# A change to a kernel

A Trainium2 kernel in raw Bass. Each change is traced through the code before it is run; then its result is given, and at the end why.

## The inputs

From the reference program:

~~~python
D_MODEL = 1024
BATCH = 1
SEQ = 1024
DEPTH = 4
N_MIXERS = 3
BLOCK_Q = 128
EPS = 1e-6
GLA_HEADS = 4
GLA_KEY_DIM = D_MODEL // 2
GLA_VAL_DIM = D_MODEL
GLA_DK = GLA_KEY_DIM // GLA_HEADS
GLA_DV = GLA_VAL_DIM // GLA_HEADS
GLA_GATE_RANK = 16
GLA_GATE_NORMALIZER = 16.0
GLA_CHUNK = 64
GLA_IN = 2 * GLA_KEY_DIM + 2 * GLA_VAL_DIM + GLA_GATE_RANK
MLA_HEADS = 16
MLA_Q_RANK = 256
MLA_KV_RANK = 128
MLA_NOPE = 128
MLA_ROPE = 64
MLA_V = 128
MLA_WIDTH = MLA_HEADS * MLA_V
MLA_IN = MLA_Q_RANK + MLA_KV_RANK + MLA_ROPE + MLA_WIDTH
ROPE_THETA = 10000.0
SB_HEADS = 16
SB_HEAD_DIM = 64
SB_WIDTH = SB_HEADS * SB_HEAD_DIM
SB_IN = 4 * SB_WIDTH
N_GLA_LAYERS = (DEPTH + 2) // 3
N_MLA_LAYERS = (DEPTH + 1) // 3
N_SB_LAYERS = DEPTH // 3
kernel_name = "interleaved_gla_mla_stickbreaking_trunk"
_drawn_inputs = setup_inputs
def setup_inputs(seed: int = 0) -> dict:
    key = jax.random.key(seed)
    ks = jax.random.split(key, 20)
    def w(k, shape, fan_in):
        return jax.random.normal(k, shape, jnp.float32) * (fan_in ** -0.5)
    def gain(k, shape):
        return 1.0 + 0.01 * jax.random.normal(k, shape, jnp.float32)
    nA, nB, nC = N_GLA_LAYERS, N_MLA_LAYERS, N_SB_LAYERS
    return {
        "x": jax.random.normal(ks[0], (BATCH, SEQ, D_MODEL), jnp.float32),
        "norm_g": gain(ks[1], (DEPTH, D_MODEL)),
        "final_g": gain(ks[2], (D_MODEL,)),
        "gla_w_in": w(ks[3], (nA, D_MODEL, GLA_IN), D_MODEL),
        "gla_w_gate2": w(ks[4], (nA, GLA_GATE_RANK, GLA_KEY_DIM), GLA_GATE_RANK),
        "gla_b_gate": 0.1 * jax.random.normal(ks[5], (nA, GLA_KEY_DIM), jnp.float32),
        "gla_norm_g": gain(ks[6], (nA, GLA_DV)),
        "gla_w_out": w(ks[7], (nA, GLA_VAL_DIM, D_MODEL), GLA_VAL_DIM),
        "mla_w_in": w(ks[8], (nB, D_MODEL, MLA_IN), D_MODEL),
        "mla_q_norm_g": gain(ks[9], (nB, MLA_Q_RANK)),
        "mla_kv_norm_g": gain(ks[10], (nB, MLA_KV_RANK)),
        "mla_w_uq": w(ks[11], (nB, MLA_Q_RANK, MLA_HEADS * (MLA_NOPE + MLA_ROPE)), MLA_Q_RANK),
        "mla_w_ukv": w(ks[12], (nB, MLA_KV_RANK, MLA_HEADS * (MLA_NOPE + MLA_V)), MLA_KV_RANK),
        "mla_w_out": w(ks[13], (nB, MLA_WIDTH, D_MODEL), MLA_WIDTH),
        "sb_w_in": w(ks[14], (nC, D_MODEL, SB_IN), D_MODEL),
        "sb_w_out": w(ks[15], (nC, SB_WIDTH, D_MODEL), SB_WIDTH),
    }
def setup_inputs(seed=0):
    import zlib
    import numpy as np
    out = dict(_drawn_inputs(seed))
    spreads = {}
    factors = {'norm_g': 2.99,
     'final_g': 5.568,
     'gla_norm_g': 6.571,
     'mla_q_norm_g': 8.0,
     'mla_kv_norm_g': 8.0}
    for name, (base, spread) in spreads.items():
        noise = np.random.default_rng([zlib.crc32(name.encode()), seed]).standard_normal(out[name].shape)
        drawn = base * np.exp(spread * noise) if base else spread * noise
        out[name] = __import__('jax').numpy.asarray(drawn.astype(out[name].dtype))
    for name, factor in factors.items():
        out[name] = (out[name] * factor).astype(out[name].dtype)
    return out
~~~

## The kernel

This version passes the check below. Parts that the changes do not touch are left out, as marked.

~~~python
from contextlib import ExitStack
import concourse.bass as bass
from concourse import mybir
from concourse.alu_op_type import AluOpType as ALU
ACT = mybir.ActivationFunctionType
F32 = mybir.dt.float32
F16 = mybir.dt.float16
AX_X = mybir.AxisListType.X
P = 128
D = 1024
KD = D // P
T = 1024
HALF = 512
TT = T // P
EPS = 1e-6
W_SCALE = 64.0
INV_W = 1.0 / W_SCALE
EXP_LN_TABLE = 6
GLA_HEADS, GLA_DK, GLA_DV, GLA_RANK = 4, 128, 256, 16
GLA_NORMALIZER = 16.0
GLA_SUB = 32
MLA_HEADS, MLA_NOPE, MLA_ROPE, MLA_V = 16, 128, 64, 128
MLA_QR, MLA_KVR = 256, 128
SB_HEADS, SB_DIM = 16, 64
def weave(main, filler, cost):
    total_weight = sum(item[1] for item in main if item[0] == "gap")
    total_cost = sum(cost(item) for item in filler)
    out, k, weight, spent = [], 0, 0, 0
    for item in main:
        if item[0] != "gap":
            out.append(item)
            continue
        weight += item[1]
        while k < len(filler) and (spent * total_weight < weight * total_cost):
            out.append(filler[k])
            spent += cost(filler[k])
            k += 1
    return out + filler[k:]
# ... lines 39 to 53 left out
class Layer:
# ... lines 55 to 61 left out
        self.units = []
        self.items = []
# ... lines 64 to 66 left out
        sem, sb = self.sem, self.sb
# ... lines 68 to 71 left out
    def sem(self, name):
        s = self.ctx.enter_context(self.nc.semaphore(f"{self.tag}_{name}"))
        self.sems.append(s)
        return s
# ... lines 76 to 83 left out
    def first(self, slabs, kinds, banks):
# ... lines 85 to 97 left out
    def cut(self, items, names):
        out = []
        for it in items:
            if it[0] == "u" and self.units[it[1]][0] in names:
                self.is_cut.add(it[1])
                out += [("part", it[1], i) for i in range(self.PARTS - 1)]
            out.append(it)
        return out
    def open_early(self, items, units):
        out, rest, done = [], [], 0
        for it in items:
            early = it[0] != "u" and done < units
# ... lines 110 to 116 left out
    def finish_items(self, items):
        where = {it[1]: i for i, it in enumerate(items) if it[0] == "w"}
        moved = {}
        first = {}
        last = {}
        for i, it in enumerate(items):
# ... lines 123 to 136 left out
        for i, it in enumerate(items):
# ... lines 138 to 140 left out
        self.items = out
# ... lines 142 to 152 left out
    def wait_unit(self, eng, n):
        eng.wait_ge(self.acc_free[self.units[n][3]], self.turn[n])
# ... lines 155 to 163 left out
    def pe_feature_major(self, pe, n, part, act_hi, act_lo, blocks, half, width=P, col=0, stride=P):
# ... lines 165 to 168 left out
        last = len(blocks) - 1
# ... lines 170 to 177 left out
    def pe_token_major(self, pe, n, part, act_hi, act_lo, blocks, half, col=0, stride=P):
        _, _, s, b = self.units[n]
        wh, wl = self.split_of(s)
        last = len(blocks) - 1
# ... lines 182 to 191 left out
class Gate:
    def __init__(self, layer, taker="act"):
        L = self.layer = layer
# ... lines 195 to 200 left out
    def number(self, n):
        self.order.append(n)
    def act(self, act, n, out):
        L, i = self.layer, self.order.index(n)
# ... lines 205 to 215 left out
        L, i = self.layer, self.order.index(n)
# ... lines 217 to 228 left out
    def wait_done(self, eng, n):
        eng.wait_ge(self.done, self.order.index(n) + 1)
# ... lines 231 to 250 left out
class Handover:
# ... lines 252 to 255 left out
        self.rows = [net.ssum[:, self.half(c)] for c in range(2)]
# ... lines 257 to 264 left out
    REST = [("gu", 0, 1)] + [("nk", 1, k) for k in range(KD)] + [("gu", 1, 0), ("gu", 1, 1), ("gu", 2, 0), ("gu", 2, 1),
                                                              ("gu", 3, 0), ("gu", 3, 1), ("gl", 3), ("gl", 4)]
    END = [("gw", 1), ("gu", 0, 0), ("gw", 2), ("ns", 1)] + REST
    def placed(self, items, units):
        out = []
        for it in items:
            out.append(it)
            if it[0] == "u" and units[it[1]][0] == "x":
                k, c, final = units[it[1]][1][:3]
# ... lines 274 to 282 left out
    def pe(self, pe, kind, *a):
        net = self.net
        if kind == "ns":
# ... lines 286 to 289 left out
            pe.matmul(self.bank(c), net.ones[:], self.rows[c], start=True, stop=True).then_inc(self.total, 1)
# ... lines 291 to 373 left out
class FinalNorm:
# ... lines 375 to 377 left out
    END = [("ns", 1)] + [("nk", 1, k) for k in range(KD)]
# ... lines 379 to 411 left out
    def sync(self, sp, kind, *a):
        if kind == "nk":
            c, k = a
            sp.wait_ge(self.y_ready, c * KD + k + 1)
            sp.dma_start(self.out[k * P:(k + 1) * P, self.half(c)], self.y[c][k]).then_inc(self.stored, 16)
            if (c, k) == (1, KD - 1):
                sp.wait_ge(self.stored, 16 * 2 * KD)
class Residual:
    def __init__(self, layer, sq, pool_half=None, rows=None):
        L = self.layer = layer
        self.rows = rows or [layer.net.ssum[:, c * HALF:(c + 1) * HALF] for c in range(2)]
        self.sq, self.pool_half = sq, pool_half
# ... lines 424 to 426 left out
        L = self.layer
# ... lines 428 to 432 left out
    def act(self, act, n):
        L = self.layer
        _, (k, c, final, *_), _, b = L.units[n]
        if not final or c == self.pool_half:
            return
        act.wait_ge(L.acc_free[b], L.turn[n])
        if k == 0:
            out = self.rows[c]
        else:
            out = self.sq[k % 2][:]
# ... lines 443 to 451 left out
    def pool(self, pool, n):
        L = self.layer
        _, (k, c, final, *_), _, b = L.units[n]
        if not final:
            return
        s = self.rows[c]
        if c == self.pool_half:
            x = L.net.xT[:, k, c * HALF:(c + 1) * HALF]
            L.wait_unit(pool, n)
            pool.tensor_tensor(s if k == 0 else self.sq[k % 2], x, x, ALU.mult).then_inc(self.pool_sq_ready, 1)
# ... lines 462 to 468 left out
        pool.tensor_tensor(s, s, self.sq[k % 2][:], ALU.add).then_inc(self.sum_ready, 1)
class Split:
# ... lines 471 to 474 left out
    def number(self, n):
        self.order.append(n)
    def act(self, act, n, hi, scale, src=None):
        L = self.layer
        L.wait_acc(act, n + 1)
        act.activation(hi, L.bank(L.units[n][3]) if src is None else src, ACT.Copy,
                       scale=scale).then_inc(self.hi_ready, 1)
    def dve(self, dve, n, hi, lo, scale, src=None):
        L = self.layer
        b = L.units[n][3]
        dve.wait_ge(self.hi_ready, self.order.index(n) + 1)
        dve.scalar_tensor_tensor(out=lo, in0=L.bank(b) if src is None else src, scalar=scale, in1=hi,
                                 op0=ALU.mult, op1=ALU.subtract).then_inc(L.acc_free[b], 1)
def run_engines(nc, layer, program):
# ... lines 489 to 491 left out
    with nc.Block() as block:
        @block.sync
        def _(sp):
            for item in layer.items:
                owner(item).sync(sp, *item)
# ... lines 497 to 512 left out
def clear_semaphores(nc, sems):
    numbers = sorted(s.num for s in sems)
    first = 0
    for i in range(1, len(numbers) + 1):
        if i == len(numbers) or numbers[i] != numbers[i - 1] + 1:
            nc.gpsimd.sem_clear(range(numbers[first], numbers[i - 1] + 1))
            first = i
    nc.all_engine_barrier()
class StickBreaking:
# ... lines 522 to 524 left out
    OPENED = 3
# ... lines 526 to 530 left out
    def coming(cls, w_in, gain):
        slabs = [(w_in[sec * cls.PAIRS], 1024) for sec in range(4)] + [(w_in[1], 1024)]
        return Coming(gain, slabs, [(b, 0, P, name == "v", b) for b, name in enumerate("qkv")] + [(0, 1, P, False, 5)])
    def __init__(self, nc, net, tag, w_in, w_out, after):
        self.nc, self.net = nc, net
        with ExitStack() as ctx:
# ... lines 537 to 555 left out
            self.consts = sem("consts")
            self.gate = Gate(L, "dve")
            self.split = Split(L)
            self.resid = Residual(L, [self.sg[:, 0, 0:HALF], self.sg[:, 0, HALF:T]], pool_half=0)
            halves = [[t[:, c, :] for c in range(2)] for t in (self.zc[1], self.zc[2], self.zc[3], self.Lf[0])]
# ... lines 561 to 566 stand in the diff
            self.L_ready = sem("L_ready")
            self.Lh_ready = sem("Lh_ready")
            self.Ll_ready = sem("Ll_ready")
            self.s_ready = sem("s_ready")
            self.arg_ready = sem("arg_ready")
# ... lines 572 to 578 left out
            self.unit = {}
            self.build_items(w_in, w_out)
# ... lines 581 to 584 left out
        L = self.L
        L.wait_acc(act, L.last_unit_of[len(L.slabs) - L.NSPLIT + i])
    def first_items(self, w_in):
        L = self.L
        names = "qkv"
# ... lines 590 to 604 stand in the diff
            sec = "qkvg".index(name)
            for it in L.slab(w_in[sec * self.PAIRS + p], 1024, [(name, (p, c)) for c in range(2)], [5, 6, 7]):
                out.append(it)
                if it[0] != "u":
                    continue
# ... lines 610 to 612 left out
                self.unit[name, p, L.units[n][1][1]] = n
                if name == "g":
                    self.gate.number(n)
                    out.append(("gz", n))
                    later = [("g2", n)]
                else:
                    self.split.number(n)
            if name in "qk":
                out.append(("stack", name, p))
# ... lines 622 to 624 left out
    def attention(self, p):
        steps = []
        total = self.PAIRS * len(self.STEPS)
        for i in range(len(self.STEPS)):
            s = p * len(self.STEPS) + i
            out = [("lh", s + 1)] if s + 1 < total else []
            out.append(("t", s))
            if s + 1 < total:
                out.append(("ll", s + 1))
            out += [("gap", 1), ("c", s), ("a", s)]
            if s + 2 < total:
                out.append(("z", s + 2))
            out.append(("gap", 1))
            if s >= 1:
                out.append(("pv", s - 1))
            steps.append(out)
# ... lines 641 to 647 stand in the diff
        for p in range(self.PAIRS):
            for i, step in enumerate(self.attention(p)):
                if i == self.SHIFT:
                    items += weave(main, filler, lambda it: it[0] in ("u", "part"))
                    filler = L.cut(self.projections(p + 1, w_in), ("q", "k", "v", "g")) if p < final else []
                    main = []
                if p == final and i == self.OUT_FROM:
# ... lines 655 to 657 left out
                    filler, out = L.open_early(L.cut(out, ("x",)), self.OPENED)
                    items += main
                if p == final and i == self.HALF_DONE:
                    items += weave(main, filler, lambda it: it[0] == "part")
                    filler, main = out, []
                if p == final and i == self.OUT_FROM:
                    main = []
                main += step
        last = []
        for k in range(KD):
            last += L.slab(w_out[k], 1024, [("x", (k, 1, True))], self.out_banks(k, 1))
        first, last = L.open_early(L.cut(last, ("x",)), 1)
        second, last = L.open_early(last, 1)
        items += weave(main, filler, lambda it: it[0] in ("u", "part"))
        items += first + [("pv", self.PAIRS * len(self.STEPS) - 1)] + second + last
        L.finish_items(self.handover.placed(self.place_products(items), L.units))
    def place_products(self, items):
        out, waiting = [], []
        for item in items:
# ... lines 677 to 680 left out
            if item[0] == "ll":
# ... lines 682 to 685 left out
        assert not waiting
        return out
    def where(self, s):
        p, i = divmod(s, len(self.STEPS))
# ... lines 690 to 695 stand in the diff
    def pe(self, pe, kind, *a):
        L, net = self.L, self.net
        if kind in ("u", "part"):
            n, part = (*a, L.PARTS - 1)[:2]
# ... lines 700 to 709 left out
            if name == "v":
                L.pe_token_major(pe, n, part, net.h_hi, net.h_lo, range(KD), c)
            else:
                L.pe_feature_major(pe, n, part, net.h_hi, net.h_lo, range(KD), c)
# ... lines 714 to 725 stand in the diff
                k = self.k_hl[:, p % 2, h, j * P:(j + 1) * P]
                q = slice(g * HALF + off, (g + 1) * HALF)
                pe.matmul(out, k, self.q_hh[:, p % 2, h, q], start=True, stop=False)
                if j >= 4 * g:
# ... lines 730 to 732 left out
        elif kind == "t":
            s, = a
            _, first, _, _, _, off = self.where(s)
# ... lines 736 to 738 left out
            else:
                L.wait_unit(pe, self.unit["v", 0, 0])
            for h in range(2):
                out = L.bank(2 + h)[:, off:HALF]
                pe.matmul(out, self.from_here[:], self.Lh[s % 2][:, h, off:HALF], start=first, stop=False,
# ... lines 744 to 747 left out
        elif kind == "c":
            s, = a
            _, _, last, _, _, off = self.where(s)
            if last:
# ... lines 752 to 758 left out
        elif kind == "pv":
            s, = a
            p, first, last, _, j, off = self.where(s)
            pe.wait_ge(self.al_ready, s + 1)
            if first:
                for c in range(2):
                    L.wait_unit(pe, self.unit["v", p, c])
                if self.halves_before(s) >= 1:
                    pe.wait_ge(self.yt_ready, self.halves_before(s))
            for h in range(2):
                out = L.bank(4)[h * SB_DIM:(h + 1) * SB_DIM, off:HALF]
                vh = self.v_hi[:, p % 2, j, h * SB_DIM:(h + 1) * SB_DIM]
                vl = self.v_lo[:, p % 2, j, h * SB_DIM:(h + 1) * SB_DIM]
                ah, al = self.ah[s % 2][:, h, off:HALF], self.al[s % 2][:, h, off:HALF]
                pe.matmul(out, vh, ah, start=first, stop=False, skip_group_check=True)
                pe.matmul(out, vl, ah, start=False, stop=False, skip_group_check=True)
                mm = pe.matmul(out, vh, al, start=False, stop=last, skip_group_check=True)
            mm.then_inc(self.pv_done, 1)
    def dve(self, dve, kind, *a):
        L, net = self.L, self.net
        if kind == "w":
            L.dve_w(dve, *a)
        elif kind == "u":
# ... lines 782 to 787 left out
            half = slice(c * HALF, (c + 1) * HALF)
            if name in ("q", "k"):
                self.split.dve(dve, n, self.st_hi[:, half], self.st_lo[:, half], self.scale_of(name))
            elif name == "v":
                self.split.dve(dve, n, self.v_hi[:, p % 2, 4 * c:4 * c + 4, :].rearrange("p t d -> p (t d)"),
                               self.v_lo[:, p % 2, 4 * c:4 * c + 4, :].rearrange("p t d -> p (t d)"), INV_W)
        elif kind == "gz":
# ... lines 795 to 798 left out
            self.gate.dve_clamp(dve, n, self.gate_out(n))
        elif kind == "g2":
            self.gate.dve_mult(dve, a[0], self.gate_out(a[0]))
# ... lines 802 to 810 left out
        elif kind == "ll":
# ... lines 812 to 829 left out
    def scale_of(self, name):
        return INV_W * SB_DIM ** -0.5 if name == "q" else INV_W
    def dve_y(self, dve, s):
# ... lines 833 to 835 left out
        self.gate.wait_done(dve, self.unit["g", p, g])
# ... lines 837 to 840 left out
    def act(self, act, kind, *a):
        L, net = self.L, self.net
        if kind == "w":
            L.act_w(act, *a)
        elif kind == "u":
            n, = a
            name, payload, _, b = L.units[n]
            if name == "x":
                self.resid.act(act, n)
                return
# ... lines 851 to 860 stand in the diff
                    act.wait_ge(self.pv_done, len(self.STEPS) * (p - 1))
                self.split.act(act, n, self.v_hi[:, p % 2, 4 * c:4 * c + 4, :].rearrange("p t d -> p (t d)"), INV_W)
        elif kind == "gz":
            self.gate.act(act, a[0], self.gate_out(a[0]))
        elif kind == "z":
# ... lines 866 to 880 left out
        elif kind == "lh":
# ... lines 882 to 896 left out
        elif kind == "pv":
            s, = a
            p, _, last, g, _, _ = self.where(s)
            if last:
# ... lines 901 to 903 left out
    def pool(self, pool, kind, *a):
        L = self.L
# ... lines 906 to 931 left out
        elif kind == "pv":
            s, = a
            p, _, last, g, _, _ = self.where(s)
            if last:
                pool.wait_ge(self.yh_ready, 2 * p + g + 1)
                y = slice(g * HALF, (g + 1) * HALF)
                pool.tensor_tensor(self.y_lo[:, p, y], self.yt[:], self.y_hi[:, p, y],
                                   ALU.subtract).then_inc(self.yl_ready, 1)
    def sync(self, sp, kind, *a):
        L = self.L
# ... lines 942 to 953 stand in the diff
                    pairs = [(self.q_hh, 0, hi), (self.q_hh, 1, hi), (self.q_ll, 0, lo), (self.q_ll, 1, lo)]
# ... lines 955 to 962 stand in the diff
    SCALE = (MLA_NOPE + MLA_ROPE) ** -0.5
    MASK = -60000.0
    MASK_GAIN = 32768.0
    @classmethod
    def coming(cls, w, gain):
        slabs = [(w["latent"][b], 1024) for b in range(4)] + [(w["gate"][0], 1024)]
        return Coming(gain, slabs, [(i, 0, P, False, b) for i, b in enumerate(cls.ACC)] + [(0, 1, P, False, 4)])
    def __init__(self, nc, net, tag, w, q_gain, kv_gain, rope, after):
        self.nc, self.net, self.w = nc, net, w
        self.rows = (q_gain, kv_gain, rope)
        with ExitStack() as ctx:
# ... lines 974 to 1001 left out
            self.gate, self.split = Gate(L), Split(L)
            self.resid = Residual(L, [self.rt[0][:], self.rt[1][:]], pool_half=0,
                                  rows=[self.st_hi[:].bitcast(F32), net.ssum[:, HALF:T]])
            halves = [[t[:, c * HALF:(c + 1) * HALF] for c in range(2)] for t in self.cm]
            self.handover = Handover(L, net, after, halves[0], halves[1], self.kt, self.resid.wait_sums,
                                     self.wait_out_slab)
            self.handover.rows = self.resid.rows
            self.handover.BEHIND, self.handover.END = self.BEHIND, self.END
# ... lines 1010 to 1021 left out
            self.unit, self.ropes, self.group_end = {}, [], {}
            self.build_items()
            net.guests_from = L.base + len(L.slabs)
            run_engines(nc, L, self)
            clear_semaphores(nc, L.sems)
    def wait_out_slab(self, act, i):
        L = self.L
        L.wait_acc(act, L.last_unit_of[len(L.slabs) - L.NSPLIT + i])
# ... lines 1030 to 1036 stand in the diff
        if item[0] in ("s", "pv"):
            return (5 if item[0] == "s" else 3) * (item[1] % TT + 1)
        if item[0] not in ("u", "part"):
            return 0
        name = self.L.units[item[1]][0]
        return {"x": 12, "g": 24, "qn": 24, "kn": 12, "v": 12, "qr": 24}[name]
    def add_units(self, slabs, order):
        L, out, todo = self.L, [], []
        for dram, cols, units in slabs:
# ... lines 1046 to 1048 left out
        for i in order:
# ... lines 1050 to 1055 left out
            else:
                self.unit[(name, *payload)] = n
            if name == "g":
                self.gate.number(n)
                out.append(("gz", n))
            elif name in ("qn", "kn", "v"):
                self.split.number(n)
            elif name in ("qr", "kr"):
                self.ropes.append((name[0], *payload))
        assert not any(units for _, units in todo)
        return out
    def gate_slab(self, h):
        return self.w["gate"][h], 1024, [("g", (h, c)) for c in range(2)]
# ... lines 1069 to 1072 left out
    def out_slab(self, group, part, halves=range(2)):
        final = group == MLA_HEADS // self.GROUP - 1
        return self.w["out"][group * 4 + part], 1024, [("x", (2 * part + k, c, final, group)) for k in range(2)
                                                       for c in halves]
    def filling(self, h):
# ... lines 1078 to 1087 left out
        names = sorted(made, key=turns.index)
        items = self.add_units([made[k] for k in names], [names.index(k) for k in turns])
        if h % 2 and h + 1 < MLA_HEADS:
            at = [i for i, it in enumerate(items) if it[0] == "u"][1:3]
            for c, i in reversed(list(enumerate(at))):
# ... lines 1093 to 1096 left out
    def build_items(self):
        L = self.L
        first = L.first([(self.w["latent"][b], 1024) for b in range(3)],
                        [("c", lambda c, b=b: (b, c)) for b in range(3)], (self.ACC, [4] + self.ACC[:2]))
        for it in first:
            self.unit[("c", *L.units[it[1]][1])] = it[1]
# ... lines 1103 to 1107 left out
        items = [("start",)] + first[0:5] + [("sums", 0), ("root", 0), first[5], ("latent", 0), keys[0], ("sums", 1),
# ... lines 1109 to 1112 left out
        L.split_early = range(4, 1000)
        last = MLA_HEADS * TT - 1
        items += [("s", 0), ("m", 0), ("d", 0)]
        main, filler = [], []
        for t in range(last + 1):
            h, i = divmod(t, TT)
            if i == 0:
                filler = self.filling(h)
            if h + 1 == MLA_HEADS and i == self.OUT_CLOSES:
                opened, out = L.open_early(L.cut(self.last_out(0), ("x",)), 3)
                items += weave_even(main, L.cut(filler, ("x", "g")) + opened, self.pe_cost)
                main, filler = [], out
            elif i == TT - 1 and h + 1 < MLA_HEADS:
                items += weave_even(main, L.cut(filler, ("x", "g")), self.pe_cost)
                main, filler = [], []
            main += [("s", t + 1), ("m", t + 1), ("gap", 1)] if t < last else []
            main += [("pv", t - 1)] if t else []
            main += [("d", t + 1)] if t < last else []
            if h % 2 and h + 1 < MLA_HEADS and 1 <= i < 5:
                main += self.stage_items(h + 1, range(2 * i - 2, 2 * i))
            main += [("gap", 1)]
# ... lines 1134 to 1140 stand in the diff
        for part in range(4):
            out += self.add_units([self.out_slab(MLA_HEADS // self.GROUP - 1, part, (c,))], [0, 0])
        return out
    def place_gates(self, items):
        out, taken, open_, units, done = [], [], [], 0, -1
# ... lines 1146 to 1168 left out
    def pe(self, pe, kind, *a):
        L, net = self.L, self.net
# ... lines 1171 to 1194 left out
        elif kind == "sums":
            c, = a
            for part, blocks in enumerate(((0, 1), (2,))):
                pe.wait_ge(self.csq_ready, 3 * c + blocks[-1] + 1)
                for b in blocks:
                    sq = self.csq[:, b * T + c * HALF:b * T + (c + 1) * HALF]
                    mm = pe.matmul(L.bank(2 * part + c), net.ones[:], sq, start=(b == blocks[0]),
                                   stop=(b == blocks[-1]))
                mm.then_inc(self.ctot, 1)
        elif kind == "s":
            t, = a
            h, i = divmod(t, TT)
            if i == 0:
                for name in ("qn", "kn"):
                    for c in range(2):
                        L.wait_unit(pe, self.unit[name, h, c])
# ... lines 1211 to 1217 left out
            q = slice(i * P, (i + 1) * P)
            w = (i + 1) * P
            for k0 in range(0, w, HALF):
                k = slice(k0, min(w, k0 + HALF))
# ... lines 1222 to 1231 left out
        elif kind == "pv":
# ... lines 1233 to 1235 left out
            if i == 0:
                for c in range(2):
                    L.wait_unit(pe, self.unit["v", h, c])
# ... lines 1239 to 1248 left out
    def dests(self, name, h, c):
        half = slice(c * HALF, (c + 1) * HALF)
# ... lines 1251 to 1254 left out
    def rope_buffers(self, r):
        which, _, c = self.ropes[r]
        half = slice(c * HALF, (c + 1) * HALF)
# ... lines 1258 to 1260 left out
    def dve(self, dve, kind, *a):
        L, net = self.L, self.net
        if kind == "w":
            L.dve_w(dve, *a)
        elif kind == "root":
            c, = a
            half = slice(c * HALF, (c + 1) * HALF)
# ... lines 1268 to 1270 left out
        elif kind == "latent":
            c, = a
            dve.wait_ge(self.gain_in, 32)
            for b in range(3):
                dve.wait_ge(self.chi, 3 * c + b + 1)
                hi, lo, src = self.latent_parts(b, c)
                dve.scalar_tensor_tensor(out=lo, in0=src, scalar=self.cgain[:, b:b + 1], in1=hi,
                                         op0=ALU.mult, op1=ALU.subtract).then_inc(self.clo, 1)
        elif kind == "u":
# ... lines 1280 to 1282 left out
            half = slice(c * HALF, (c + 1) * HALF)
# ... lines 1284 to 1340 left out
        elif kind == "pv":
            t, = a
            if t % 4 == 3:
                h, c = divmod(t // 4, 2)
                dve.wait_ge(self.pv_done, t + 1)
                self.gate.wait_done(dve, self.unit["g", h, c])
# ... lines 1347 to 1352 left out
    def latent_parts(self, b, c):
        half = slice(c * HALF, (c + 1) * HALF)
        src = self.cf[:, b * T + c * HALF:b * T + (c + 1) * HALF]
# ... lines 1356 to 1358 left out
    def act(self, act, kind, *a):
        L, net = self.L, self.net
# ... lines 1361 to 1368 left out
        elif kind == "latent":
            c, = a
            act.wait_ge(self.gain_in, 32)
            for b in range(3):
                act.wait_ge(self.cr_ready, 3 * c + b + 1)
                hi, _, src = self.latent_parts(b, c)
                act.activation(hi, src, ACT.Copy, scale=self.cgain[:, b:b + 1]).then_inc(self.chi, 1)
# ... lines 1376 to 1435 left out
    def pool(self, pool, kind, *a):
        L, net = self.L, self.net
# ... lines 1438 to 1445 left out
        elif kind == "latent":
            c, = a
            for b in range(3):
                part = int(b == 2)
                self.crs.wait_done(pool, 2 * c + part)
                src = self.latent_parts(b, c)[2]
                pool.tensor_tensor(src, src, self.cr[part][:, c * HALF:(c + 1) * HALF],
                                   ALU.mult).then_inc(self.cr_ready, 1)
        elif kind == "rope":
# ... lines 1455 to 1457 left out
            L.wait_unit(pool, self.unit[which + "r", p, c])
            pool.tensor_tensor(s, s, b, ALU.add).then_inc(self.rsum, 1)
        elif kind == "stage":
# ... lines 1461 to 1467 left out
            rows = slice(x * MLA_ROPE + j * self.ROPE_X, x * MLA_ROPE + (j + 1) * self.ROPE_X)
            for part, src in enumerate((self.st_hi, self.st_lo)):
                at = (2 * x + part) * self.ROPE_X
                pool.dma_start(self.qr[at:at + self.ROPE_X, (2 * p + j) % 4, half],
                             src[rows, half]).then_inc(self.stacked[p % 2], 16)
# ... lines 1473 to 1479 left out
        elif kind == "pv":
            t, = a
            if t % 4 == 3:
                h, c = divmod(t // 4, 2)
                at = slice(c * HALF, (c + 1) * HALF)
# ... lines 1485 to 1488 left out
    def sync(self, sp, kind, *a):
        L = self.L
        if kind == "start":
            q_gain, kv_gain, rope = self.rows
            sp.dma_start(self.cgain[:, 0:2], q_gain).then_inc(self.gain_in, 16)
            sp.dma_start(self.cgain[:, 2:3], kv_gain).then_inc(self.gain_in, 16)
            sp.dma_start(self.cos[:], rope[0]).then_inc(self.rope_in, 16)
            sp.dma_start(self.sin[:], rope[1]).then_inc(self.rope_in, 16)
        elif kind == "w":
            L.sync_w(sp, *a)
        elif kind == "d":
            t, = a
            w = (t % TT + 1) * P
            sp.wait_ge(self.pl_ready, t + 1)
            if t >= 2:
                sp.wait_ge(self.pv_done, t - 1)
            sp.dma_start_transpose(self.pt[t % 2][:, 0:2 * w].rearrange("p (j q) -> p j q", q=P),
                                   self.ph[t % 2][:, 0:2 * w]).then_inc(self.turned[t % 2], 16)
class GatedLinear:
# ... lines 1508 to 1515 left out
    def __init__(self, nc, net, tag, w, head_gain, after=None, result=None):
        self.nc, self.net, self.w = nc, net, w
        self.head_gain = head_gain
        with ExitStack() as ctx:
# ... lines 1520 to 1525 left out
            self.sp = sb("softplus", [P, TT, GLA_HEADS * GLA_DK], F32)
# ... lines 1527 to 1541 left out
            self.gate, self.split = Gate(L), Split(L)
            self.resid = Residual(L, [self.e[0][:, 0:HALF], self.e[0][:, HALF:T]])
            spare = [self.sp[:, i, :] for i in range(TT)]
            if after:
                self.handover = Handover(L, net, after, spare[0:2], spare[2:4], spare[4:8], self.resid.wait_sums,
# ... lines 1547 to 1571 left out
            self.unit = {}
# ... lines 1573 to 1577 left out
        L = self.L
        L.wait_acc(act, L.last_unit_of[len(L.slabs) - L.NSPLIT + i])
    def add_slab(self, dram, cols, units):
        L, out, later = self.L, [], []
        for it in L.slab(dram, cols, units, self.ACC):
            out.append(it)
            if it[0] == "u":
                n = it[1]
                name, payload, _, _ = L.units[n]
                self.unit[(name, *payload)] = n
                out += later
                later = []
                if name == "v":
                    self.split.number(n)
                if name == "g":
                    self.gate.number(n)
# ... lines 1594 to 1608 left out
    def build_items(self):
        L = self.L
        names, cost = ("q", "k", "v", "g"), lambda it: it[0] in ("u", "part")
        first = L.first([(self.w["a_low"], KD * GLA_RANK), (self.w["q"][0], 1024), (self.w["k"][0], 1024)],
                        [(name, lambda c: (0, c)) for name in ("a_low", "q", "k")], ((0, 1, 4), (5, 6, 7)))
        for it in first:
            self.unit[(L.units[it[1]][0], *L.units[it[1]][1])] = it[1]
        items = [("start",)] + first
        ahead = self.project("v", 0, 0) + self.project("v", 0, 1)
        main = []
        for i in range(TT):
            main += [("gap", 1), ("lg", i)]
        items += weave(main + [("gap", 1)], L.cut(ahead, names), cost)
        for h in range(GLA_HEADS):
            main = [("b", h), ("gap", 4), ("ek", h), ("eq", h), ("gap", 6), ("ed", h), ("aq", h, 0), ("gap", 5),
                    ("aq", h, 1), ("gap", 5), ("a", h, 0), ("edT", h), ("aq", h, 2), ("gap", 5), ("a", h, 1),
                    ("qs", h, 0), ("aq", h, 3), ("kl", h), ("gap", 5), ("a", h, 2), ("qs", h, 1), ("gap", 4),
                    ("a", h, 3), ("gap", 4), ("as", h)]
# ... lines 1627 to 1647 stand in the diff
    def kv_out(self, c):
        return self.net.psum[:, (6, 7, 2, 3)[c // 2], (c % 2) * GLA_DV:(c % 2 + 1) * GLA_DV]
    def qe_halves(self, c):
        both = self.e[0][:].bitcast(F16)[:, c * T:(c + 1) * T]
        return both[:, 0:HALF], both[:, HALF:T]
    def state_group(self, c):
        return slice(0, 3) if c == 0 else slice(3, self.NC - 1)
    def pe(self, pe, kind, *a):
        L, net = self.L, self.net
# ... lines 1657 to 1673 left out
        elif kind == "lg":
# ... lines 1675 to 1677 left out
            L.wait_unit(pe, self.unit["a_low", 0, 0])
            L.wait_unit(pe, self.unit["a_low", 0, 1])
# ... lines 1680 to 1683 left out
        elif kind == "b":
# ... lines 1685 to 1688 left out
            for c in range(self.NC):
                mm = pe.matmul(self.banks(2)[:, c * P:(c + 1) * P], self.sp[:, c, h * GLA_DK:(h + 1) * GLA_DK],
# ... lines 1691 to 1700 left out
        elif kind == "a":
# ... lines 1702 to 1708 left out
            for c in range(self.NC):
                keys = slice(c * P + lo, c * P + lo + GLA_SUB)
# ... lines 1711 to 1713 left out
        elif kind == "kv":
# ... lines 1715 to 1717 left out
            for c in range(2):
                for d in range(2):
                    L.wait_unit(pe, self.unit["v", h, c, d])
# ... lines 1721 to 1725 left out
        elif kind == "o":
# ... lines 1727 to 1731 left out
            for d in range(2):
                cols = slice(d * P, (d + 1) * P)
                for i in range(4 * c, 4 * c + 4):
# ... lines 1735 to 1739 left out
                    if i:
                        tok = slice((i - 4 * c) * P, (i - 4 * c + 1) * P)
# ... lines 1742 to 1745 left out
        elif kind == "on":
# ... lines 1747 to 1756 left out
    def dve(self, dve, kind, *a):
        L, net = self.L, self.net
        if kind == "w":
            L.dve_w(dve, *a)
        elif kind == "u":
# ... lines 1762 to 1767 left out
            if name == "v":
                self.split.dve(dve, n, *self.v_out(n), INV_W, self.v_bank(n))
# ... lines 1770 to 1772 left out
            h, half = payload[0], slice(c * HALF, (c + 1) * HALF)
            if name == "a_low":
                dve.wait_ge(self.consts, 7)
                out, src, scale = self.a_low[0:GLA_RANK, half], L.bank(b)[0:GLA_RANK, :], INV_W
            else:
# ... lines 1778 to 1782 left out
                out, src = (self.q if name == "q" else self.k)[:, half], L.bank(b)
                scale = INV_W * GLA_DK ** -0.5 if name == "q" else INV_W
            dve.tensor_scalar(out, src, scale, None, ALU.mult).then_inc(L.acc_free[b], 1)
        elif kind == "gz":
            self.gate.dve_clamp(dve, a[0], self.gate_out(a[0]))
        elif kind == "g2":
            self.gate.dve_mult(dve, a[0], self.gate_out(a[0]))
# ... lines 1790 to 1848 left out
        elif kind == "a":
# ... lines 1850 to 1853 left out
            rows = slice(j * GLA_SUB, (j + 1) * GLA_SUB)
# ... lines 1855 to 1901 left out
        elif kind == "y":
# ... lines 1903 to 1905 left out
            for d, src in enumerate((self.qe, self.b)):
                self.gate.wait_done(dve, self.unit["g", h, c, d])
# ... lines 1908 to 1914 left out
    def act(self, act, kind, *a):
        L, net = self.L, self.net
# ... lines 1917 to 1944 left out
        elif kind == "eq":
# ... lines 1946 to 1949 left out
            last = self.b[:].rearrange("p (c t) -> p c t", t=P)[:, :, P - 1:P]
            act.activation(self.blast[:].unsqueeze(2), last, ACT.Exp).then_inc(self.blast_ready, 1)
# ... lines 1952 to 1998 left out
        elif kind == "y":
            h, c = a
            half = slice(c * HALF, (c + 1) * HALF)
            for d, src in enumerate((self.qe, self.b)):
                act.wait_ge(self.yt_ready, 4 * h + 2 * c + d + 1)
                act.activation(self.y_hi[:, 2 * h + d, half], src[:, half], ACT.Copy).then_inc(self.yh_ready, 1)
    def pool(self, pool, kind, *a):
        L = self.L
# ... lines 2007 to 2022 left out
        elif kind == "eq":
            h, = a
            pool.wait_ge(self.eq, h + 1)
            for c in range(2):
                L.wait_unit(pool, self.unit["q", h, c])
# ... lines 2028 to 2035 left out
        elif kind == "as":
            h, = a
            pool.wait_ge(self.ath, h + 1)
            lo, src, hi = (t[:].rearrange("p c t -> p (c t)") for t in (self.at_lo, self.at, self.at_hi))
            pool.tensor_tensor(lo, src, hi, ALU.subtract).then_inc(self.atl, 1)
    def sync(self, sp, kind, *a):
        L = self.L
        if kind == "start":
            sp.dma_start(self.hgain[:], self.head_gain).then_inc(self.gain_in, 16)
            sp.dma_start(self.wg2[0:GLA_RANK, :], self.w["gate2"]).then_inc(self.gain_in, 16)
            sp.dma_start(self.wg2[GLA_RANK:GLA_RANK + 1, :], self.w["b_gate"]).then_inc(self.gain_in, 16)
        elif kind == "w":
            L.sync_w(sp, *a)
class Net:
# ... lines 2050 to 2067 left out
    def load(self, sp, s, dram, cols):
        if s >= Layer.NLOAD:
            sp.wait_ge(self.w_lo_done, s - Layer.NLOAD + 1)
            sp.wait_ge(self.w_hi_done, s - Layer.NLOAD + 1)
        sp.dma_start(self.wf[s % Layer.NLOAD][:, 0:cols], dram).then_inc(self.w_loaded[s % Layer.NLOAD], 16)
# ... lines 2073 to 2096 left out
class Opening:
# ... lines 2098 to 2116 left out
    def sem(self, name):
        s = self.ctx.enter_context(self.nc.semaphore(f"opening_{name}"))
        self.sems.append(s)
        return s
# ... lines 2121 to 2152 left out
    def sync(self, sp, kind, *a):
        if kind == "gains":
            for i, row in enumerate(self.gain_rows):
                sp.dma_start(self.net.gains[:, i, :], row).then_inc(self.gains_in, 16)
        elif kind == "x":
            c, k = a
            half = slice(c * HALF, (c + 1) * HALF)
            sp.dma_start(self.net.xT[:, k, half], self.x_in[k * P:(k + 1) * P, half]).then_inc(self.x_loaded[c][k], 16)
# ... lines 2161 to 2195 left out
def lay_out(inputs):
# ... lines 2197 to 2221 left out
    rows = LatentAttention.GROUP * MLA_V
# ... lines 2223 to 2240 left out
~~~

## The check

Each version is built for the chip and then run in the instruction-level simulator with its race detector on. The run must end, and the outputs must be finite and agree with the reference within bounds. A version can fail by a data race, a semaphore race, a deadlock, NaN or inf, wrong values, a read of memory that it has not written, or a refusal by the build. The simulator fills memory that was never written with NaN and refuses most reads of bytes that still belong to an earlier tile.

## Change 1, to the kernel above

~~~diff
--- before.py
+++ after.py
@@ -561,6 +561,7 @@
             self.handover = Handover(L, net, after, halves[0], halves[1], halves[2] + halves[3],
                                      self.resid.wait_sums, self.wait_out_slab)
             self.staged_sent = [sem("stacks_even"), sem("stacks_odd")]
+            self.first_sent = sem("stacks_first_half")
             self.z_ready = sem("z_ready")
             self.zc_ready = sem("zc_ready")
             self.e_ready = sem("e_ready")
@@ -590,15 +591,14 @@
         units = L.first([(w_in[sec * self.PAIRS], 1024) for sec in range(3)],
                         [(name, lambda c: (0, c)) for name in names], ((0, 1, 2), (5, 6, 7)))
         out = []
-        for i, name in enumerate(names):
-            for c in range(2):
-                it = units[3 * c + i]
-                self.unit[name, 0, c] = it[1]
-                self.split.number(it[1])
-                out.append(it)
+        for name, c in (("q", 0), ("q", 1), ("k", 0), ("v", 0), ("k", 1), ("v", 1)):
+            it = units[3 * c + names.index(name)]
+            self.unit[name, 0, c] = it[1]
+            self.split.number(it[1])
+            out.append(it)
             if name in "qk":
-                out.append(("stack", name, 0))
-        return out
+                out.append(("stack", name, 0, c))
+        return out[:-1], out[-1:]
     def projections(self, p, w_in, names="qkvg"):
         L, out, later = self.L, [], []
         for name in names:
@@ -641,7 +641,8 @@
         return steps
     def build_items(self, w_in, w_out):
         L = self.L
-        items = [("start",)] + self.first_items(w_in) + [("z", 0), ("lh", 0), ("ll", 0), ("z", 1)]
+        first, values = self.first_items(w_in)
+        items = [("start",)] + first + [("z", 0), ("lh", 0), ("ll", 0)] + values + [("z", 1)]
         filler = L.cut(self.projections(0, w_in, "g"), ("g",))
         main = []
         final = self.PAIRS - 1
@@ -690,6 +691,8 @@
         g, j = self.STEPS[i]
         off = max(0, j - 4 * g) * P
         return p, j == 4 * g + 3, j == 0, g, j, off
+    def staged(self, p):
+        return 192 * (p // 2 + 1)
     def halves_before(self, s):
         p, i = divmod(s, len(self.STEPS))
         return 2 * p + (i >= 4)
@@ -714,12 +717,16 @@
         elif kind == "z":
             s, = a
             p, _, _, g, j, off = self.where(s)
-            pe.wait_ge(self.staged_sent[p % 2], 192 * (p // 2 + 1))
+            if p == 0:
+                pe.wait_ge(self.first_sent, 192)
+            if p or g:
+                pe.wait_ge(self.staged_sent[p % 2], self.staged(p))
             if s >= 1:
                 pe.wait_ge(self.zc_ready, s)
             else:
                 pe.wait_ge(self.consts, 5)
-                L.wait_unit(pe, self.unit["q", 0, 0])
+                for c in range(2):
+                    L.wait_unit(pe, self.unit["q", 0, c])
                 L.wait_unit(pe, self.unit["k", 0, 0])
             for h in range(2):
                 out = L.bank(h)[:, off:HALF]
@@ -851,10 +858,14 @@
             p, c = payload
             half = slice(c * HALF, (c + 1) * HALF)
             if name in ("q", "k"):
-                if name == "k":
-                    act.wait_ge(self.staged_sent[p % 2], 192 * (p // 2) + 128)
+                if name == "k" and p == 0:
+                    act.wait_ge((self.first_sent, self.staged_sent[0])[c], 128)
+                elif name == "k":
+                    act.wait_ge(self.staged_sent[p % 2], self.staged(p) - 64)
                 elif p >= 1:
-                    act.wait_ge(self.staged_sent[(p - 1) % 2], 192 * ((p - 1) // 2 + 1))
+                    if p == 1:
+                        act.wait_ge(self.first_sent, 192)
+                    act.wait_ge(self.staged_sent[(p - 1) % 2], self.staged(p - 1))
                 self.split.act(act, n, self.st_hi[:, half], self.scale_of(name))
             elif name == "v":
                 if p >= 2:
@@ -942,12 +953,15 @@
         if kind == "w":
             L.sync_w(sp, *a)
         elif kind == "stack":
-            name, p = a
-            for c in range(2):
+            name, p = a[:2]
+            halves = a[2:] or range(2)
+            for c in halves:
                 L.wait_unit(sp, self.unit[name, p, c])
             if p >= 2:
                 sp.wait_ge(self.z_ready, len(self.STEPS) * (p - 1))
             hi, lo = self.st_hi, self.st_lo
+            tokens = slice(halves[0] * HALF, (halves[-1] + 1) * HALF)
+            sent = self.first_sent if a[2:] == (0,) else self.staged_sent[p % 2]
             for h in range(2):
                 rows = slice(h * SB_DIM, (h + 1) * SB_DIM)
                 if name == "q":
@@ -955,8 +969,8 @@
                 else:
                     pairs = [(self.k_hl, 0, hi), (self.k_hl, 1, lo)]
                 for dst, part, src in pairs:
-                    sp.dma_start(dst[part * SB_DIM:(part + 1) * SB_DIM, p % 2, h, :],
-                                 src[rows, :]).then_inc(self.staged_sent[p % 2], 16)
+                    sp.dma_start(dst[part * SB_DIM:(part + 1) * SB_DIM, p % 2, h, tokens],
+                                 src[rows, tokens]).then_inc(sent, 16)
 class LatentAttention:
     GROUP = 4
     ROPE_X = MLA_ROPE // 2
@@ -1030,7 +1044,8 @@
     ACC = [5, 6, 7]
     BEHIND = {0: [("nk", 0, 0)], 1: [("nk", 0, 1), ("nk", 0, 2)], 2: [("nk", 0, 3), ("nk", 0, 4)],
               3: [("nk", 0, 5), ("nk", 0, 6)], 4: [("nk", 0, 7), ("gw", 0)], 5: [], 6: [("gw", 1)]}
-    END = [("gu", 0, 0), ("gw", 2), ("ns", 1)] + Handover.REST
+    END = [("gu", 0, 0), ("gw", 2), ("gu", 0, 1), ("gu", 1, 0), ("ns", 1)] + [("nk", 1, k) for k in range(KD)] + [
+        ("gu", 1, 1), ("gu", 2, 0), ("gu", 2, 1), ("gu", 3, 0), ("gu", 3, 1), ("gl", 3), ("gl", 4)]
     OUT_CLOSES = 5
     ORDER = "uuuuuugrgr", "uuguuguuxrxrxx"
     def pe_cost(self, item):
@@ -1134,7 +1149,7 @@
         main += [("gap", 2), ("pv", last)]
         items += weave_even(main, filler, self.pe_cost)
         early, tail = L.open_early(L.cut(self.last_out(1), ("x",)), 2)
-        items += [("ns", 0)] + early + tail
+        items += early + [("ns", 0)] + tail
         L.finish_items(self.handover.placed(self.place_gates(items), L.units))
     def last_out(self, c):
         out = []
@@ -1627,21 +1642,28 @@
             final = h + 1 == GLA_HEADS
             filler = self.project("v", h, 1) if final else []
             filler += self.project("g", h, 0) + self.project("g", h, 1)
-            if not final:
+            if final:
+                filler, gate = filler[:-4], filler[-4:]
+            else:
                 filler += self.project("v", h + 1, 0)
             items += weave(main, L.cut(filler, names), cost)
-            main = [("kv", h), ("gap", 6), ("o", h, 0), ("sq", h, 0), ("gap", 2), ("o", h, 1), ("on", h, 0), ("gap", 3),
-                    ("sq", h, 1), ("y", h, 0), ("gap", 3), ("on", h, 1), ("gap", 3), ("y", h, 1), ("gap", 4)]
             if not final:
+                main = [("kv", h), ("gap", 6), ("o", h, 0), ("sq", h, 0), ("gap", 2), ("o", h, 1), ("on", h, 0),
+                        ("gap", 3), ("sq", h, 1), ("y", h, 0), ("gap", 3), ("on", h, 1), ("gap", 3), ("y", h, 1),
+                        ("gap", 4)]
                 filler = self.project("v", h + 1, 1) if h + 2 < GLA_HEADS else []
                 filler += self.project("q", h + 1) + self.project("k", h + 1)
                 items += weave(main, L.cut(filler, names), cost)
+        unit, first_product, take_out, product = gate
+        main = [("kv", h), first_product, ("gap", 12), ("o", h, 0), ("sq", h, 0), ("gap", 2), ("o", h, 1),
+                ("sq", h, 1), take_out, ("gap", 4), ("on", h, 0), ("gap", 3), ("y", h, 0), product, ("on", h, 1),
+                ("gap", 3), ("y", h, 1)]
         last = []
         for c in range(2):
             for k in range(KD):
                 last += L.slab(self.w["out"][k], 1024, [("x", (k, c, True))], self.ACC)
         early, last = L.open_early(L.cut(last, ("x",)), 2)
-        items += weave(main, early, cost) + last
+        items += weave(main, L.cut([unit], names) + early, cost) + last
         L.finish_items(self.handover.placed(items, L.units))
     def banks(self, b, n=2):
         return self.net.psum[:, b:b + n, :].rearrange("p a b -> p (a b)")
~~~

### Trace

1. Hunks in order.
 - `first_sent` is a new semaphore in StickBreaking.
 - `first_items` issues q0, q1, k0, v0, k1, v1, with one stack item per half, and returns v1 apart.
 - `build_items` puts v1 behind `("z", 0), ("lh", 0), ("ll", 0)`.
 - `staged(p)` gives 192 * (p // 2 + 1).
 - PE "z" waits on `first_sent` for pair 0 and on `staged_sent` for `p or g`, plus unit q01.
 - ACT "u" has new waits before it overwrites `st_hi`.
 - SP "stack" copies column slices `tokens` of q_hh, q_ll and k_hl.
 - LatentAttention `END` moves `gu 0 1` and `gu 1 0` ahead of `ns 1`; `ns 0` moves behind `early`.
 - GatedLinear's last gate unit moves into the final output phase, and `sq 1` goes ahead of `on 0`.

2. Staging counts. One q half is 2 heads times 4 pairs, so 8 DMAs of 16, or 128. One k half is 2 times 2, so 4 DMAs, or 64. For pair 0 half 0, `a[2:] == (0,)` is true, because `a` is a tuple, so `first_sent` ends at 192. Half 1 gives `staged_sent[0]` 192. Pair 1 uses `staged_sent[1]`: `a[2:]` is empty, halves is `range(2)`, tokens is 0:1024, and it reaches 192. Pair 2 lifts `staged_sent[0]` to 384, and `staged(2)` = 192 * 2 = 384. The constants agree.

3. May k overwrite `st_hi` while q copies still read it? For p = 0, `act.wait_ge((self.first_sent, self.staged_sent[0])[c], 128)` needs every q copy of that half. The k copies that add 64 are issued only after `L.wait_unit(sp, ...)` for that k unit, which follows ACT's own wait, so no k increment can stand in for a q one. The Trainium skill's DMA page says only the full 16 per DMA means all data landed; 128 is the full sum of eight. `st_lo` is written by DVE behind `hi_ready`, so it inherits the order. For p = 2, `staged(p) - 64` is 320 = 192 + 128, the old value. Pair 1's q waits for `first_sent` 192 and `staged_sent[0]` 192, covering both k halves. No overwrite is open.

4. Does z of pair 0, g = 0 read unstaged columns? `q = slice(g * HALF + off, (g + 1) * HALF)` stays in 0:512. From `last` being j == 0 and `first` being j == 4g + 3, g = 0 has j in 3..0, so `k_hl` columns lie below 512. Both are complete at `first_sent` 192. Steps with g = 1 add `staged_sent[0]` 192. The half-1 copies still in flight write columns 512:1024 of the same tiles, which are disjoint bytes.

5. PSUM under z 0. `units[3 * c + i]` with `((0, 1, 2), (5, 6, 7))` puts q0, k0, v0 in banks 0, 1, 2 and q1, k1, v1 in 5, 6, 7; `coming` confirms 0, 1, 2 and 5. z writes `L.bank(h)`, banks 0 and 1. The s = 0 branch waits on unit q00 and unit k00, so both have been evacuated. "t" writes banks 2 and 3 and waits on unit v00. v1 accumulates in bank 7 and does not meet them.

6. Order of counts after the reorder. `split.number` follows the new list: q0, q1, k0, v0, k1, v1. ACT and DVE walk the same items, so the n-th `hi_ready` still belongs to the n-th entry; no split unit stands between k1 and v1, as the g filler goes to the gate. `wait_acc(act, n + 1)` counts units on PE: the guests come as q0, k0, v0, q1, then k1 and v1, which matches c-major numbers. v1 stays before every g unit, since `values` precedes the first woven step.

7. Can v1 behind z 0 deadlock? PE z 0 needs `first_sent` 192, consts 5 and units q00, q01, k00, all from earlier items. `lh` and `ll` follow z 0 and show no visible need of v1. "pv" waits on both v units, and the first pv comes in step 1, after `values`. Copies are issued in item order by SP, and each waits on earlier items. No cycle appears. `out[-1:]` is the v1 unit, since v is last and appends no stack item.

8. Semaphore end state. All of `first_sent`'s 192 is awaited by PE and by ACT at p = 1 before `clear_semaphores`. Nothing else increments it.

9. LatentAttention `END`. Old entries: gu 00, gw 2, ns 1, gu 01, eight nk 1, gu 10 through 31, gl 3, gl 4. The new list holds the same multiset. `gu 1 0` is the first part of k half 0 and needs weight `gw 1`, in `BEHIND[6]`, and blocks of `nk 0`, which stand in `BEHIND[0..4]`. Both precede. Its bank is 1. Does `ns 1` write bank 1? `self.bank(c)` stands in left-out lines, so this remains open. The guard of gu on its bank is left out too.

10. `early + [("ns", 0)] + tail`. `open_early` takes non-"u" items for two units, so ns 0 now follows two openings and precedes every final c = 1 unit, whose `BEHIND[0]` carries `nk 0 0`. The ns 0 sum is still before its consumer. The openings wait on banks freed by items placed earlier. Closed on the printed order.

11. GatedLinear's `filler[-4:]`. `add_slab` appends a unit and then `out += later`, so a g slab plausibly ends u1, g2 of u0, gz of u1, g2 of u1, matching `unit, first_product, take_out, product`; the gz/g2 lines are left out here, though StickBreaking shows `later = [("g2", n)]` the same way. The gate's products stay in number order.

12. Is u1 emitted before `take_out`? Total gap weight is 12 + 2 + 4 + 3 + 3 = 24. Suppose two parts per unit: the filler costs 2 + 2 = 4. At the first gap the test `spent * 24 < 12 * 4` admits spent 0 and 1, so the part and u1 go out there. With four parts, 4 + 6 = 10, and five items with a cost pass, u1 included. So u1 stands before `("o", h, 0)`, ahead of gz.

13. Can an x opening wait on u1's bank before `take_out`? The openings start as early as the first or second gap, before `sq 1`. With three banks in ACC the two x units take the other two, whose previous units' takers come earlier. With two banks the second opening would need u1's bank and could block o 1. ACC is left out, so nothing printed shows the cycle.

14. `sq 1` ahead of `on 0`. This needs separate squares, or a wait met by PE's on 0, which does not depend on sq 1. The sq bodies are left out. `y` reads `src[:, half]` of qe and b per c, so those destinations are separate halves. y(h, 1) waits for g(h, 1, 1), whose `product` precedes it, and y(h, 0) needs only c = 0 gates.

15. Weighing. The printed lines close the staging split, counts, banks and order. What remains is hidden: ACC's length, the sq buffers and the handover bank; if one fails, a deadlock is likeliest. The riskiest new access is PE reading `k_hl` and `q_hh` in z 0 while half 1 is still being copied, closed by `pe.wait_ge(self.first_sent, 192)` with disjoint `tokens`. A pass is forecast.

Verdict before the run: it passes the check (chance of passing: 77 in 100).

### Result

The version passed the check. It also gave the right result on a Trainium2 chip.

## Why change 1 passed

A near version failed with a semaphore race:

~~~text
SemaphoreRace: Activation (I-18621) waits for semaphore $200 sb_stacks_first_half >= 64, which can be met by SP (I-18028) (incremented it to 16), SP (I-18029) (incremented it to 32), SP (I-18030) (incremented it to 48), SP (I-18031) (incremented it to 64) and also by SP (I-18032) (incremented it to 80), SP (I-18033) (incremented it to 96), SP (I-18034) (incremented it to 112), SP (I-18035) (incremented it to 128): on hardware the wait may pass after either.
~~~

From that version to this one:

~~~diff
--- before.py
+++ after.py
@@ -693,5 +693,5 @@
         return p, j == 4 * g + 3, j == 0, g, j, off
     def staged(self, p):
-        return 192 * (p // 2 + 1) - (96 if p % 2 == 0 else 0)
+        return 192 * (p // 2 + 1)
     def halves_before(self, s):
         p, i = divmod(s, len(self.STEPS))
@@ -719,5 +719,5 @@
             p, _, _, g, j, off = self.where(s)
             if p == 0:
-                pe.wait_ge(self.first_sent, 96)
+                pe.wait_ge(self.first_sent, 192)
             if p or g:
                 pe.wait_ge(self.staged_sent[p % 2], self.staged(p))
@@ -860,10 +860,10 @@
             if name in ("q", "k"):
                 if name == "k" and p == 0:
-                    act.wait_ge((self.first_sent, self.staged_sent[0])[c], 64)
+                    act.wait_ge((self.first_sent, self.staged_sent[0])[c], 128)
                 elif name == "k":
                     act.wait_ge(self.staged_sent[p % 2], self.staged(p) - 64)
                 elif p >= 1:
                     if p == 1:
-                        act.wait_ge(self.first_sent, 96)
+                        act.wait_ge(self.first_sent, 192)
                     act.wait_ge(self.staged_sent[(p - 1) % 2], self.staged(p - 1))
                 self.split.act(act, n, self.st_hi[:, half], self.scale_of(name))
~~~

The place most easily broken is `st_hi`: ACT writes k of half 0 into the columns from which SP's q copies may still be reading. For pair 0 one q half is four `pairs` for each of two heads, so eight DMAs of 16 each, 128. `act.wait_ge((self.first_sent, self.staged_sent[0])[c], 128)` asks for that whole sum. The k copies cannot supply any of it, because SP reaches them only after waiting on the k unit that ACT has yet to write.

The near version waited for 64. Its message shows that I-18028 to I-18031 can meet the wait, and I-18032 to I-18035 as well: any four of eight unordered copies are enough. The rule is the message's, and the Trainium skill's DMA page agrees: completion is not FIFO per issuing engine, and only the full count shows that all data landed.

The same undercount stood in the two `first_sent` waits of 96, PE's in z and ACT's for pair 1, and in `staged` for even pairs, 96 short. They are the same fault by the code, though the message names only ACT's wait for 64; they were not run alone. All of these waits now ask for full sums: 128, 192 and 192 * (p // 2 + 1).

The trace in hindsight. The forecast was right. Steps 2 and 3 decided it: 8 × 16 = 128 for a q half, 4 × 16 = 64 for a k half, 192 together, and the k copies held behind ACT's own wait. Step 4 adds that z of g = 0 reads only columns below 512. 

Steps 6, 9, 10, 11, 13 and 14 rested partly on left-out lines: the guests' order, the handover's bank, `open_early`, `project`'s tail, `ACC` and the sq buffers. Step 12 supposed `PARTS`; its sums 24, 4 and 10 recount. The pass settles these doubts for the simulator, and the chip gave the right result too.

To carry over. When a batch of DMA copies is split over several semaphores, recount how many copies raise each one, and require every wait that guards a reused source or a later read to equal the full sum of the copies it stands for.
